# A change to a kernel

A Trainium2 kernel in raw Bass. Each change is traced through the code before it is run; then its result is given, and at the end why.

## The inputs

From the reference program:

~~~python
D_MODEL = 1024
BATCH = 1
SEQ = 512
DEPTH = 2
CHUNK = 64
Q_BLOCK = 128
EPS = 1e-6
GDN_WIDTH = D_MODEL // 2
GDN_HEAD_DIM = 128
GDN_HEADS = GDN_WIDTH // GDN_HEAD_DIM
CONV_K = 4
FOX_WIDTH = D_MODEL - GDN_WIDTH
FOX_HEAD_DIM = 64
FOX_HEADS = FOX_WIDTH // FOX_HEAD_DIM
MEM_TOKENS = 256
MEM_HEADS = 4
MEM_HEAD_DIM = D_MODEL // MEM_HEADS
PEER_HEADS = 8
PEER_KEYS = 128
PEER_EXPERTS = PEER_KEYS * PEER_KEYS
PEER_QDIM = 256
PEER_HALF = PEER_QDIM // 2
PEER_TOPK = 16
PEER_TOKEN_BLOCK = 128
IN_COLS = 3 * GDN_WIDTH + GDN_WIDTH + 2 * GDN_HEADS + 3 * FOX_WIDTH + FOX_HEADS
kernel_name = "hybrid_gdn_fox_peer_trunk"
_drawn_inputs = setup_inputs
def setup_inputs(seed: int = 0) -> dict:
    key = jax.random.key(seed)
    ks = jax.random.split(key, 26)
    nrm = jax.random.normal
    D = D_MODEL
    def gain(k, n):
        return 1.0 + 0.02 * nrm(k, (DEPTH, n), jnp.float32)
    dt = jnp.exp(jax.random.uniform(ks[5], (DEPTH, GDN_HEADS), jnp.float32,
                                    minval=np.log(1e-3), maxval=np.log(1e-1)))
    return {
        "x": nrm(ks[0], (BATCH, SEQ, D), jnp.float32),
        "mem": nrm(ks[1], (BATCH, MEM_TOKENS, D), jnp.float32),
        "mix_norm": gain(ks[2], D),
        "w_in": nrm(ks[3], (DEPTH, D, IN_COLS), jnp.float32) * D ** -0.5,
        "conv_w": nrm(ks[4], (DEPTH, CONV_K, 1, 3 * GDN_WIDTH), jnp.float32) * CONV_K ** -0.5,
        "a_log": jnp.log(jax.random.uniform(ks[6], (DEPTH, GDN_HEADS), jnp.float32, minval=1.0, maxval=16.0)),
        "dt_bias": dt + jnp.log(-jnp.expm1(-dt)),
        "gdn_out_norm": gain(ks[7], GDN_HEAD_DIM),
        "fox_q_norm": gain(ks[8], FOX_HEAD_DIM),
        "fox_k_norm": gain(ks[9], FOX_HEAD_DIM),
        "fox_f_bias": 2.0 + 0.5 * nrm(ks[10], (DEPTH, FOX_HEADS), jnp.float32),
        "w_out": nrm(ks[11], (DEPTH, D, D), jnp.float32) * D ** -0.5,
        "xattn_norm": gain(ks[12], D),
        "mem_norm": gain(ks[13], D),
        "w_mq": nrm(ks[14], (DEPTH, D, D), jnp.float32) * D ** -0.5,
        "w_mkv": nrm(ks[15], (DEPTH, D, 2 * D), jnp.float32) * D ** -0.5,
        "mq_norm": gain(ks[16], MEM_HEAD_DIM),
        "mk_norm": gain(ks[17], MEM_HEAD_DIM),
        "w_mo": nrm(ks[18], (DEPTH, D, D), jnp.float32) * D ** -0.5,
        "ffn_norm": gain(ks[19], D),
        "w_pq": nrm(ks[20], (DEPTH, D, PEER_HEADS * PEER_QDIM), jnp.float32) * D ** -0.5,
        "sub_keys": nrm(ks[21], (DEPTH, 2, PEER_HEADS, PEER_KEYS, PEER_HALF), jnp.float32) * PEER_HALF ** -0.5,
        "expert_u": nrm(ks[22], (DEPTH, PEER_EXPERTS, D), jnp.float32) * D ** -0.5,
        "expert_v": nrm(ks[23], (DEPTH, PEER_EXPERTS, D), jnp.float32) * PEER_HEADS ** -0.5,
    }
def setup_inputs(seed=0):
    import zlib
    import numpy as np
    out = dict(_drawn_inputs(seed))
    spreads = {}
    factors = {'xattn_norm': 3.627, 'mem_norm': 3.042, 'mq_norm': 3.55, 'mk_norm': 3.547}
    for name, (base, spread) in spreads.items():
        noise = np.random.default_rng([zlib.crc32(name.encode()), seed]).standard_normal(out[name].shape)
        drawn = base * np.exp(spread * noise) if base else spread * noise
        out[name] = __import__('jax').numpy.asarray(drawn.astype(out[name].dtype))
    for name, factor in factors.items():
        out[name] = (out[name] * factor).astype(out[name].dtype)
    return out
~~~

## The kernel

This version passes the check below. Parts that the changes do not touch are left out, as marked.

~~~python
import concourse.bass as bass
import numpy as np
from concourse import mybir
from contextlib import ExitStack
P = 128
D = 1024
SEQ = 512
DEPTH = 2
NT = SEQ // P
DC = D // P
CH = 64
GH = 4
# ... lines 13 to 17 left out
PH = 8
TOPK = 16
CONV_K = 4
NEXP_HI = 128
EPS = 1e-6
N_PAIRS = 11
PAIR_VS, PAIR_OUT, PAIR_MQ, PAIR_MK, PAIR_MV, PAIR_MO, PAIR_PQ = 3, 4, 5, 6, 7, 8, 9
WCHUNKS = 4
NEG = -1e30
# ... lines 27 to 34 stand in the diff
PC = {}
_at = 0
for _name, _n in (("mix", DC), ("xattn", DC), ("mem", DC), ("ffn", DC), ("conv", 12 * CONV_K), ("gdn_out", 1),
                  ("fox_q", 1), ("fox_k", 1), ("mq", 2), ("mk", 2), ("dt", GH), ("a_log", GH), ("f_bias", FH)):
    PC[_name] = _at
    _at += _n
# ... lines 41 to 43 left out
CC = {}
_at = 0
for _name, _n in (("ident", P), ("ones", P), ("tri_chunk", P), ("tri", P), ("strict", P),
                  ("level", LEVELS * P), ("causal", P), ("iota", P), ("row", 2 * NROW - 1), ("row2", 2 * NROW - 2), ("bias", 6)):
# ... lines 48 to 50 left out
def constants():
# ... lines 52 to 57 left out
    put("ident", np.eye(P))
# ... lines 59 to 65 left out
    put("iota", np.broadcast_to(b, (P, P)))
# ... lines 67 to 69 left out
    put("bias", np.broadcast_to(np.array([EPS, 0.0, 0.0, 0.0, 0.0, 0.0]), (P, 6)))
    put_rows = c[0:NROW, CC["bias"]:]
    put_rows[:, 1] = [1.0] * 8 + [1.0 / FD] * 16
    put_rows[:, 2] = [np.log(P ** -0.5)] * 4 + [0.0] * 4 + [np.log(FD ** -0.5)] * 8 + [0.0] * 8
    return c
def trunk_kernel(nc, x, mem, weights, params, consts, keys, expert_u, expert_v, out):
# ... lines 76 to 82 stand in the diff
    with ctx:
        def sb(name, shape, dt=f32):
            return ctx.enter_context(nc.sbuf_tensor(name, shape, dt))
        def sem(name):
            return ctx.enter_context(nc.semaphore(name))
        X = sb("X", [P, NT, D])
# ... lines 89 to 93 left out
        sb("arena", [P, ARENA])
        par = sb("par", [P, NPAR])
        cst = sb("cst", [P, NCONST])
        stats = sb("stats", [P, 256])
        PS = ctx.enter_context(nc.psum_tensor("PS", [P, 8, 512], f32))
        ident = cst[:, CC["ident"]:CC["ident"] + P]
# ... lines 100 to 104 left out
        iota = cst[:, CC["iota"]:CC["iota"] + P]
# ... lines 106 to 118 left out
        def area(name, offset, *dims, dt=f32):
            n = int(np.prod(dims))
            assert offset + n <= ARENA, (name, offset, dims)
            return nc.alloc_sbuf_tensor_at(name, [P, *dims], dt, offset=base + 4 * offset)[:]
        def area_r(name, offset, *dims):
            return area(name, offset, *dims, dt=f32r)
        def along(v, n):
            a = v.shape[1]
            return v.rearrange("p (a o) -> p a o", o=1).to_broadcast([P, a, n])
# ... lines 128 to 174 left out
        nmax = sb("nmax", [P, 32])
        rsum = sb("rsum", [P, 32])
        rinv = sb("rinv", [P, 32])
        crow_all = area("crow_all", 2 * 1024, FH, SEQ)
        fq_hi, fq_lo, fk_hi = (area_r(name, 24 * RW + i * 4 * SEQ, 4, SEQ) for i, name in enumerate(("fq_hi", "fq_lo", "fk_hi")))
        fk_lo = area_r("fk_lo", 24 * RW + 12 * SEQ + NT * 512, 4, SEQ)
        memx = area("memx", 0, MT, D)
        memT = area("memT", 2048, DC, MEM)
        mem_hi, mem_lo = area_r("mem_hi", 16384, DC, MEM), area_r("mem_lo", 2048, DC, MEM)
        qx = area("qx", 4096, DC, SEQ)
        kx = area("kx", 8192, DC, MEM)
        vx = area("vx", 10240, MT, D)
        xtmp = area("xtmp", 12288, 8, 512)
        h_hi, h_lo = area_r("h_hi", 0, DC, SEQ), area_r("h_lo", 4096, DC, SEQ)
# ... lines 189 to 191 left out
        hot_own = area("hot", 8192, 2, 2, HOT * P)
        def hot(t, s):
            return hot_own[:, s] if s < 2 else scores[:, t, (s - 2) * 2 * HOT * P:(s - 1) * 2 * HOT * P].rearrange("p (k n) -> p k n", k=2)
        u_raw = area("u_raw", 10240, 2, DC * P)
        u_hi, u_lo = area_r("u_hi", 12288, 2, DC * P), area_r("u_lo", 14336, 2, DC * P)
        act_ring = area("act_ring", 16384, 2, SEQ)
        picked = area("picked", 17408, 3, P)
        digitf = area("digitf", 17792, 2, P)
        digits = area("digits", 18048, 2, P, dt=u32)
        gstage = area("gstage", 26624, NEXP_HI, P)
        rest = area("rest", 43008, 4, P)
# ... lines 203 to 220 stand in the diff
        w_free = [sem("w_free0"), sem("w_free1")]
        layer_left, cleared, layer_entered = sem("layer_left"), sem("cleared"), sem("layer_entered")
        local = []
        def lsem(name):
            s = sem(name)
            local.append(s)
            return s
        stage_done = lsem("stage_done")
        rstd_ready, hn_ready, transposed, gained = lsem("rstd_ready"), lsem("hn_ready"), lsem("transposed"), lsem("gained")
        pad_zeroed, proj_done, raw_stored, conv_done = lsem("pad_zeroed"), lsem("proj_done"), lsem("raw_stored"), lsem("conv_done")
        softarg, softexp, gate_cols = lsem("softarg"), lsem("softexp"), lsem("gate_cols")
        sq_ready, ss_done, rs_ready, normed = lsem("sq_ready"), lsem("ss_done"), lsem("rs_ready"), lsem("normed")
        cums_done, cums_stored, cols_ready = lsem("cums_done"), lsem("cums_stored"), lsem("cols_ready")
        gb_done, gb_stored = lsem("gb_done"), lsem("gb_stored")
        kq_done, kq_used, diff_ready, decay_ready, mask_ready = (lsem("kq_done"), lsem("kq_used"), lsem("diff_ready"),
                                                                 lsem("decay_ready"), lsem("mask_ready"))
        eg_ready, qd_ready = lsem("eg_ready"), lsem("qd_ready")
        lev_ready, p_done, p_stored = lsem("lev_ready"), lsem("p_done"), lsem("p_stored")
        inv_done, inv_stored = lsem("inv_done"), lsem("inv_stored")
        uw_done = lsem("uw_done")
        ws_done, vnew_ready = lsem("ws_done"), lsem("vnew_ready")
        chunk_done, state_ready, o_stored = lsem("chunk_done"), lsem("state_ready"), lsem("o_stored")
        att_done, max_ready, exp_ready, prob_ready = lsem("att_done"), lsem("max_ready"), lsem("exp_ready"), lsem("prob_ready")
        pt_done, pt_stored, pv_done, o_ready = lsem("pt_done"), lsem("pt_stored"), lsem("pv_done"), lsem("o_ready")
        ot_done, ot_stored = lsem("ot_done"), lsem("ot_stored")
        crow_saved, crow_loaded = lsem("crow_saved"), lsem("crow_loaded")
        fqk_hi_ready = lsem("fqk_hi_ready")
        gemm_done = lsem("gemm_done")
        xg_done, xg_stored = lsem("xg_done"), lsem("xg_stored")
        sc_done, sc_stored = lsem("sc_done"), lsem("sc_stored")
        gate_diff, gate_exp, picks_ready, pickT_done, pickT_stored = (lsem("gate_diff"), lsem("gate_exp"), lsem("picks_ready"),
                                                                      lsem("pickT_done"), lsem("pickT_stored"))
        x_hi_ready, x_lo_ready = lsem("x_hi_ready"), lsem("x_lo_ready")
# ... lines 254 to 259 stand in the diff
        v_loaded = [lsem(f"v_loaded{r}") for r in range(QUAD)]
        gate_loaded = [lsem("gate_loaded0"), lsem("gate_loaded1")]
        saved_loaded = [lsem("saved_loaded0"), lsem("saved_loaded1")]
        uhi_ready, ulo_ready, vhi_ready, vlo_ready = lsem("uhi_ready"), lsem("ulo_ready"), lsem("vhi_ready"), lsem("vlo_ready")
        act_done, gelu_done, wt_ready, whi_ready, wlo_ready = (lsem("act_done"), lsem("gelu_done"), lsem("wt_ready"),
                                                               lsem("whi_ready"), lsem("wlo_ready"))
        tile_used, y_done = lsem("tile_used"), lsem("y_done")
# ... lines 267 to 279 left out
        def _(sp):
            sp.dma_start(X[:], x.rearrange("(t p) d -> p t d", p=P)).then_inc(x_loaded, 16)
            with nc.sync.Fori(0, DEPTH) as l:
                w_layer = weights[bass.ds(l, 1)].rearrange("l q s p n -> (l q) s p n")
                with nc.sync.Fori(0, N_PAIRS) as q:
                    for s in range(2):
                        sp.wait_ge(w_free[s], l * N_PAIRS + q + 1)
                        sp.dma_start(wring[:, s].rearrange("p c n -> p (c n)"),
                                     w_layer[bass.ds(q, 1), s].rearrange("q p n -> (q p) n")).then_inc(w_loaded[s], 16)
                u_layer = expert_u[bass.ds(l, 1)].rearrange("l i p n -> (l i) p n")
                v_layer = expert_v[bass.ds(l, 1)].rearrange("l (i p) n -> p (l i) n", p=P)
                def load_u(n, slot):
                    sp.wait_ge(uhi_ready, n + 1)
                    sp.wait_ge(ulo_ready, n + 1)
                    sp.dma_start(u_raw[:, slot], u_layer[bass.ds(n, 1)].rearrange("i p n -> (i p) n")).then_inc(u_loaded[slot], 16)
                sp.wait_ge(stage_done, 4 * (S_NORM3 + 1))
                with nc.sync.Fori(0, NEXP_HI // 2) as j:
                    for slot in range(2):
                        load_u(j * 2 + slot, slot)
# ... lines 299 to 310 stand in the diff
                for r in range(QUAD):
                    load_v(r, r)
                sp.wait_ge(stage_done, 4 * (S_PICK + 1))
                for slot in range(2):
                    sp.wait_ge(act_saved[slot], 16 * NEXP_HI // 2)
                def load_pair(g, ks):
                    for k in ks:
                        half, r = k // QUAD, k % QUAD
                        if r == 0:
                            sp.wait_ge(wt_ready, g * PAIR + (k + 4))
                            load_gated(g * 2 + half, half)
                        sp.wait_ge(vhi_ready, g * PAIR + (k + 1))
                        sp.wait_ge(vlo_ready, g * PAIR + (k + 1))
                        load_v(g * PAIR + k, r)
                load_pair(0, range(QUAD, PAIR))
                with nc.sync.Fori(1, NEXP_HI // PAIR) as g:
                    load_pair(g, range(PAIR))
                sp.wait_ge(stage_done, 4 * (S_PEER + 1))
                layer_end(sp, l)
            sp.dma_start(out.rearrange("(t p) d -> p t d", p=P), X[:]).then_inc(out_stored, 16)
            sp.wait_ge(out_stored, 16)
        @block.tensor
        def _(pe):
            mm = nc.tensor.matmul
# ... lines 335 to 378 left out
            def row_sums(base, lhsTs, squares):
                for i, lhsT in enumerate(lhsTs):
                    pe.wait_ge(sq_ready, base + i + 1)
                    mm(PS[0:NROW, 0, :], lhsT, squares[:, (base + i) % 2, :], start=i == 0, stop=i == len(lhsTs) - 1).then_inc(ss_done, 1)
# ... lines 383 to 393 left out
            with nc.tensor.Fori(0, DEPTH) as l:
                pe.sem_inc(act_done, 2)
                pe.sem_inc(spread_done, 4)
                pe.sem_inc(w_used, WCHUNKS)
                pe.sem_inc(tile_used, QUAD)
# ... lines 399 to 428 left out
                for h in range(GH):
# ... lines 430 to 432 left out
                    mm(PS[:, bank, :], sel(h, GH), row_T[0:GH, :], start=True, stop=True).then_inc(gb_done, 1)
# ... lines 434 to 586 left out
                for i in range(MH):
                    pe.wait_ge(normed, 20 + i + 1)
                    mm(PS[:, 2 + i % 4, 0:MEM], sel(i, NROW), xtmp[0:NROW, 5, 0:MEM], start=True, stop=True).then_inc(bc_done, 1)
# ... lines 590 to 634 left out
                for t in range(NT):
                    if t >= 2:
                        pe.wait_ge(sc_stored, t - 1)
                    for k in range(16):
                        last = mm(PS[:, 4 * (t % 2) + k // 4, (k % 4) * P:(k % 4 + 1) * P], qp[:, k, t * P:(t + 1) * P], keys_sb[:, k, :],
# ... lines 640 to 642 left out
                def expert_acts(n, slot):
                    pe.wait_ge(uhi_ready, n + 3)
                    pe.wait_ge(ulo_ready, n + 3)
                    pe.wait_ge(gelu_done, n + 1)
                    for c in range(DC):
                        cs = slice(c * P, (c + 1) * P)
                        last = parts_product(PS[:, slot, :], u_hi[:, slot, cs], u_lo[:, slot, cs], h_hi[:, c, :], h_lo[:, c, :],
# ... lines 650 to 668 stand in the diff
                                pe.wait_ge(hot_ready, step + 1)
# ... lines 670 to 676 stand in the diff
                    r = k % QUAD
                    pe.wait_ge(vhi_ready, g * PAIR + (k + 1 + QUAD))
# ... lines 679 to 685 stand in the diff
                        if final:
                            last.then_inc(y_done, 1)
                    if not final:
                        last.then_inc(tile_used, 1)
                n_pairs = NEXP_HI // PAIR
                for k in range(PAIR):
                    expert_values(0, k, k == 0, False)
                with nc.tensor.Fori(1, n_pairs - 1) as g:
                    for k in range(PAIR):
                        expert_values(g, k, False, False)
                for k in range(PAIR):
                    expert_values(n_pairs - 1, k, False, k == PAIR - 1)
# ... lines 698 to 700 left out
        def _(act):
# ... lines 702 to 706 left out
            def rstd(base, tiles):
                cols = slice(base, base + tiles)
                fn(rstd_col[:, cols], ss_col[:, cols], ACT.Ln, bias=eps_col, scale=1.0 / D)
                act.drain()
                fn(rstd_col[:, cols], rstd_col[:, cols], ACT.Exp, bias=zero_col, scale=-0.5).then_inc(rstd_ready, tiles)
# ... lines 712 to 733 left out
            with nc.scalar.Fori(0, DEPTH) as l:
                act.dma_start(par[:], params[bass.ds(l, 1)].rearrange("l p n -> (l p) n")).then_inc(par_loaded, 16)
# ... lines 736 to 739 left out
                act.sem_inc(vhi_ready, QUAD)
# ... lines 741 to 745 left out
                with nc.scalar.Fori(0, PAIR_VS) as q:
                    for s in range(2):
                        split_w(l, q, s, LATE)
                        split_w(l, q + s, 1 - s, EARLY)
                        for m in range(4):
                            b = s * 4 + m
                            act.wait_ge(proj_done, q * 8 + (b + 1))
                            fn(raw[:, bass.ds(q * 8 + b, 1), 3:RW].rearrange("p o n -> p (o n)"), PS[:, b, :], ACT.Copy).then_inc(raw_stored, 1)
# ... lines 754 to 799 left out
                for h in range(GH):
                    if h >= 2:
                        act.wait_ge(qd_ready, h - 1)
                    fn(tmp[:, 6 + h % 2, :], gb[:, h, :], ACT.Exp).then_inc(eg_ready, 1)
# ... lines 804 to 928 left out
                def gelu_saved(n, half_n, slot, first=False):
                    if not first:
                        act.wait_ge(act_saved[slot], half_n * 16)
                    gelu(n, slot)
                    act.wait_ge(gelu_done, n + 3)
                    act.dma_start(acts_dram[bass.ds(n, 1)].rearrange("i p n -> (i p) n"), act_ring[:, slot]).then_inc(act_saved[slot], 16)
                def acts_step(j, slot, first=False, final=False):
                    if not final:
                        split_u(j * 2 + (slot + 2), j + 1, slot)
                    gelu_saved(j * 2 + slot, j, slot, first)
                def gates_store(t, i):
                    n = NEXP_HI // GATE_CHUNKS
                    act.dma_start(gates_dram[t, :, bass.ds(i * n, n), :].rearrange("j i t -> j (i t)"),
                                  gstage[:, bass.ds(i * n, n), :].rearrange("j i t -> j (i t)")).then_inc(gates_out, 16)
                split_u(0, 0, 0)
                split_u(1, 0, 1)
                for t in range(NT):
# ... lines 946 to 966 stand in the diff
                    fn(pickT[:, 0:3, :].rearrange("p k n -> p (k n)"), PS[:, 4, 0:3 * P], ACT.Copy).then_inc(pickT_stored, 1)
                    acts_step(pairs - 1 + j0, 1)
                    if t:
                        act.wait_ge(gates_out, 16 * GATE_CHUNKS * t)
                    def spread_pair(j, final=False):
                        for slot in range(2):
                            acts_step(j + (j0 + pairs), slot, final=final)
                            for m in range(HOTS_PER_U):
                                ring = slot * HOTS_PER_U + m
                                step = j * (2 * HOTS_PER_U) + ring
# ... lines 977 to 983 stand in the diff
                        spread_pair(U_SPREAD // 2 - 1, final=True)
                    act.wait_ge(spread_stored, 2 + (t + 1) * HOTS)
                stage_end(act, l, S_PICK)
                with nc.scalar.Fori(0, NEXP_HI // PAIR) as g:
                    def split_v(k):
                        act.wait_ge(v_loaded[k % QUAD], g * 32 + 16 * (k // QUAD) + 16)
                        act.wait_ge(tile_used, g * PAIR + (k + 1))
                        fn(v_hi[:, k % QUAD, :], v_raw[:, k % QUAD, :], ACT.Copy).then_inc(vhi_ready, 1)
                    def split_gated(k):
                        act.wait_ge(wt_ready, g * PAIR + (k + 9))
                        act.wait_ge(tile_used, g * PAIR + (k + 1))
                        fn(g_hi[:, k % QUAD, :], wt_ring[:, k % 2, :], ACT.Copy).then_inc(whi_ready, 1)
                    for k in range(PAIR):
# ... lines 997 to 1001 left out
        def _(dve):
            v = nc.vector
            def norm(base, src, tiles, gain, dst):
                def evacuate(t):
                    k = base + t
                    dve.wait_ge(transposed, k + 1)
                    for half in range(2):
                        last = v.tensor_tensor(dst[:, 4 * half:4 * half + 4, t * P:(t + 1) * P], heads(2 * (k % 2) + half),
                                               along(par[:, PC[gain] + 4 * half:PC[gain] + 4 * half + 4], P), ALU.mult)
                    last.then_inc(gained, 1)
                for t in range(tiles):
# ... lines 1013 to 1016 left out
                    v.tensor_scalar(hn[:, k % 2, :], src[:, t, :], rstd_col[:, k:k + 1], None, ALU.mult).then_inc(hn_ready, 1)
# ... lines 1018 to 1020 left out
            def add_residual(base):
                for s in range(2):
                    for t in range(NT):
                        dve.wait_ge(gemm_done, base + s * NT + t + 1)
                        xs = X[:, t, s * 512:(s + 1) * 512]
                        v.tensor_tensor(xs, PS[:, s * NT + t, :], xs, ALU.add)
            def norm_items(base, items, apply, buf, between=None):
                for i, item in enumerate(items):
                    if i >= 2:
                        dve.wait_ge(ss_done, base + i - 1)
                    v.tensor_tensor(buf[:, (base + i) % 2, :], item, item, ALU.mult).then_inc(sq_ready, 1)
                if between is not None:
                    between()
                for i in range(len(items)):
                    dve.wait_ge(bc_done, base + i + 1)
                    apply(i, PS[:, 2 + i % 4, :])
            def split_x(x0, dst, src, hi, step=1):
                for i in range(DC // step):
                    cs = slice(i * step, (i + 1) * step)
# ... lines 1040 to 1045 stand in the diff
                dve.sem_inc(wt_ready, PAIR)
                dve.sem_inc(vlo_ready, QUAD)
                dve.sem_inc(wlo_ready, 2)
                norm(0, X, NT, "mix", hT)
                stage_end(dve, l, S_NORM1)
                split_x(XP_MIX, x_lo, hT, x_hi)
                dve.wait_ge(pad_zeroed, 1)
                with v.Fori(0, 12) as m:
                    dve.wait_ge(raw_stored, m + 9)
                    row = raw[:, bass.ds(m, 1), :].rearrange("p o n -> p (o n)")
                    dst = conv[:, bass.ds(m, 1), :].rearrange("p o n -> p (o n)")
                    def tap(j):
                        return par[:, bass.ds(m * CONV_K + PC["conv"] + j, 1)]
                    v.tensor_scalar(dst, row[:, 0:SEQ], tap(0), None, ALU.mult)
                    for j in range(1, CONV_K):
                        dve.drain()
                        last = v.scalar_tensor_tensor(dst, row[:, j:j + SEQ], tap(j), dst, ALU.mult, ALU.add)
# ... lines 1063 to 1066 left out
                v.tensor_tensor(small[:, :, 0:4], small[:, :, 0:4], dtb, ALU.add)
                v.tensor_tensor(small[:, :, 8:16], small[:, :, 8:16], fbb, ALU.add)
                dve.drain()
                v.tensor_scalar(small[:, :, 8:16], small[:, :, 8:16], -1.0, None, ALU.mult)
                dve.drain()
                v.scalar_tensor_tensor(soft[:, :, 0:4], small[:, :, 0:4], -1.0, small[:, :, 0:4], ALU.mult, ALU.max)
                v.scalar_tensor_tensor(soft[:, :, 8:16], small[:, :, 8:16], -1.0, small[:, :, 8:16], ALU.mult, ALU.max)
# ... lines 1074 to 1090 left out
                def apply_qk(i, rs):
                    x_i = qk_items[i]
                    if i < 8:
                        v.tensor_tensor(x_i, x_i, rs, ALU.mult).then_inc(normed, 1)
                    else:
                        v.scalar_tensor_tensor(x_i, x_i, pcol("fox_q" if i < 12 else "fox_k"), rs, ALU.mult, ALU.mult).then_inc(normed, 1)
# ... lines 1097 to 1147 left out
                for n in range(SEQ // CH):
# ... lines 1149 to 1151 left out
                    v.tensor_tensor(v_new[rows, n % 2, :], u_tok[rows, t, :], PS[rows, n % 2, :], ALU.subtract).then_inc(vnew_ready, 1)
# ... lines 1153 to 1161 left out
                def apply_o(i, rs):
                    v.scalar_tensor_tensor(yT[:, i, :], o_T[:, i, :], pcol("gdn_out"), rs, ALU.mult, ALU.mult)
                    dve.drain()
                    v.tensor_tensor(yT[:, i, :], yT[:, i, :], raw[:, 12 + i, 3:RW], ALU.mult).then_inc(normed, 1)
# ... lines 1166 to 1172 left out
                def fox_close(t):
# ... lines 1174 to 1178 left out
                    v.tensor_tensor(tmp[:, 4 + t % 2, :].rearrange("p (h n) -> p h n", n=FD),
                                    PS[:, 4 + t % 2, :].rearrange("p (h n) -> p h n", n=FD),
                                    along(rinv[:, t * FH:(t + 1) * FH], FD), ALU.mult).then_inc(o_ready, 1)
                dve.wait_ge(crow_loaded, 16)
                for i in range(NT * FH):
# ... lines 1184 to 1194 left out
                    v.tensor_reduce(nmax[:, i:i + 1], s_i[:, 0:n], AX.X, ALU.max, negate=True).then_inc(max_ready, 1)
# ... lines 1196 to 1209 left out
                def x_square(i):
# ... lines 1211 to 1215 left out
                    v.tensor_tensor(xtmp[:, 2 * (k % 2):2 * (k % 2) + 2, 0:n], src, src, ALU.mult).then_inc(sq_ready, 1)
# ... lines 1217 to 1227 left out
                def mem_normalise(i):
# ... lines 1229 to 1232 left out
                    v.tensor_scalar(p_i, p_i, rinv[:, i:i + 1], None, ALU.mult).then_inc(prob_ready, 1)
                for i in range(NT * MH):
# ... lines 1235 to 1237 left out
                    v.tensor_scalar(nmax[:, i:i + 1], nmax[:, i:i + 1], (2 * P) ** -0.5, None, ALU.mult).then_inc(max_ready, 1)
# ... lines 1239 to 1245 left out
                norm(2 * NT + MT, X, NT, "ffn", hT)
# ... lines 1247 to 1258 left out
                for t in range(NT):
# ... lines 1260 to 1263 left out
                    for h in range(PH):
                        v.tensor_tensor(cand.rearrange("p (a b) -> p a b", b=TOPK), along(top[:, 2 * h, :], TOPK),
                                        over(top[:, 2 * h + 1, :], TOPK), ALU.add)
                        dve.drain()
                        top16(cand, cand2, best[:, h, :], besti[:, h, :])
                    dve.drain()
# ... lines 1270 to 1277 stand in the diff
                    v.tensor_copy(digitf[:], digits[:])
                    dve.drain()
                    for side in range(2):
                        side_hot = scores[:, t, :].rearrange("p (k a) -> p k a", a=TOPK)
                        v.tensor_tensor(side_hot, along(digitf[:, side, :], TOPK), over(iota[:, 0:TOPK], P), ALU.is_equal)
                        dve.drain()
                        for h in range(PH):
                            v.tensor_tensor(side_hot[:, h * TOPK:(h + 1) * TOPK, :], side_hot[:, h * TOPK:(h + 1) * TOPK, :],
                                            over(topf[:, 2 * h + side, :], TOPK), ALU.mult)
                        dve.drain()
                        v.tensor_reduce(picked[:, side, :], side_hot, AX.X, ALU.add)
                        dve.drain()
                    dve.wait_ge(gate_exp, t + 1)
                    gate = picked[:, 2, :].rearrange("p (h k) -> p h k", k=TOPK)
                    v.tensor_reduce(rsum[:, 0:PH], gate, AX.X, ALU.add)
# ... lines 1293 to 1304 stand in the diff
                                v.tensor_scalar(hot(t, k)[:, 0, es], iota, hi_key, gate_col, ALU.is_equal, ALU.mult)
# ... lines 1306 to 1311 stand in the diff
                        if r == 0:
                            dve.wait_ge(gate_loaded[half], g * 16 + 16)
# ... lines 1314 to 1324 stand in the diff
                        v.tensor_tensor(g_lo[:, k % QUAD, :], wt_ring[:, k % 2, :], g_hi[:, k % QUAD, :].bitcast(f32), ALU.subtract).then_inc(wlo_ready, 1)
# ... lines 1326 to 1340 stand in the diff
        def _(pool):
            g = nc.gpsimd
            pool.wait_ge(const_loaded, 16)
            def split_w(q, s, cols=512):
                for c in range(DC):
                    pool.wait_ge(w_hi_ready, q * (2 * DC) + (s * DC + c + 1))
                    g.tensor_tensor(w_lo[:, c % WCHUNKS, 0:cols], wring[:, s, c, 0:cols], w_hi[:, c % WCHUNKS, 0:cols].bitcast(f32),
                                    ALU.subtract).then_inc(w_lo_ready, 1)
# ... lines 1349 to 1351 left out
            with g.Fori(0, DEPTH) as l:
# ... lines 1353 to 1355 left out
                with g.Fori(0, PAIR_VS) as q:
# ... lines 1357 to 1363 left out
                for t in range(NT):
# ... lines 1365 to 1367 left out
                    g.tensor_tensor(grid(5), over(strict, GH), along(beta[:, cols], P), ALU.mult)
# ... lines 1369 to 1375 left out
                for h in range(GH):
                    pool.wait_ge(eg_ready, h + 1)
                    g.tensor_tensor(qd[:, h, :], conv[:, h, :], tmp[:, 6 + h % 2, :], ALU.mult).then_inc(qd_ready, 1)
                stage_end(pool, l, S_KQ)
                for k in range(4 * LEVELS):
# ... lines 1381 to 1386 left out
                    g.tensor_tensor(tmp[:, k % 2, :].rearrange("p (h n) -> p h n", n=P),
                                    A[:, t, :].rearrange("p (h n) -> p h n", n=P), over(level(k // 4), GH), ALU.mult).then_inc(lev_ready, 1)
# ... lines 1389 to 1392 left out
                for k, pairs in ((S_OUT1, [PAIR_OUT]), (S_NORM2, []), (S_XPROJ, [PAIR_MQ, PAIR_MK, PAIR_MV]), (S_XNORM, []), (S_XATT, []),
                                 (S_OUT2, [PAIR_MO]), (S_NORM3, [])):
                    for q in pairs:
# ... lines 1396 to 1398 left out
                pool.dma_start(keys_sb.rearrange("p k n -> p (k n)"), keys[bass.ds(l, 1)].rearrange("l p n -> (l p) n")).then_inc(keys_loaded, 16)
# ... lines 1400 to 1402 left out
                def split_u(n, slot):
                    pool.wait_ge(uhi_ready, n + 3)
                    g.tensor_tensor(u_lo[:, slot, :], u_raw[:, slot, :], u_hi[:, slot, :].bitcast(f32), ALU.subtract).then_inc(ulo_ready, 1)
                for slot in range(2):
                    split_u(slot, slot)
                stage_end(pool, l, S_PQ)
                with g.Fori(1, NEXP_HI // 2) as j:
# ... lines 1410 to 1415 stand in the diff
                for s in local:
                    pool.sem_clear(s)
                pool.sem_inc(cleared, 1)
def kernel(**inputs):
    import numpy as _np
# ... lines 1421 to 1428 left out
    for l in range(DEPTH):
        w = a["w_in"][l]
        small = _np.zeros((D, 512), w.dtype)
# ... lines 1432 to 1460 left out
~~~

## The check

Each version is built for the chip and then run in the instruction-level simulator with its race detector on. The run must end, and the outputs must be finite and agree with the reference within bounds. A version can fail by a data race, a semaphore race, a deadlock, NaN or inf, wrong values, a read of memory that it has not written, or a refusal by the build. The simulator fills memory that was never written with NaN and refuses most reads of bytes that still belong to an earlier tile.

## Change 1, to the kernel above

~~~diff
--- before.py
+++ after.py
@@ -27,8 +27,12 @@
 HOT = 4
 HOTS = P // HOT
 GATE_CHUNKS = 4
-U_PER_T = NEXP_HI // NT
 U_SPREAD = 16
+U_PICK = 20
+U_FIRST = NEXP_HI - (NT - 1) * (U_PICK + U_SPREAD)
+NG = NT - 1
+GATHERS = 4
+N_SLOTS = P
 HOTS_PER_U = HOTS // U_SPREAD
 QUAD = 4
 PAIR = 2 * QUAD
@@ -76,7 +80,7 @@
     f32, u32 = mybir.dt.float32, mybir.dt.uint32
     ALU, ACT, AX = mybir.AluOpType, mybir.ActivationFunctionType, mybir.AxisListType
     f32r = mybir.dt.float32r
-    gates_dram = nc.dram_tensor("gates_dram", (NT - 1, P, NEXP_HI, P), f32, kind="Internal").ap()
+    gates_dram = nc.dram_tensor("gates_dram", (NG - 1, P, NEXP_HI, P), f32, kind="Internal").ap()
     crow_dram = nc.dram_tensor("crow_dram", (FH, SEQ), f32, kind="Internal").ap()
     acts_dram = nc.dram_tensor("acts_dram", (NEXP_HI, P, SEQ), f32, kind="Internal").ap()
     ctx = ExitStack()
@@ -203,18 +207,26 @@
         cand = area("cand", 43520, 2 * P)
         cand2 = area("cand2", 43776, 2 * P)
         v_hi, v_lo = area_r("v_hi", 0, QUAD, D), area_r("v_lo", 4096, QUAD, D)
-        g_hi, g_lo = area_r("g_hi", 8192, QUAD, SEQ), area_r("g_lo", 10240, QUAD, SEQ)
-        wt_ring = area("wt_ring", 12288, 2, SEQ)
+        g_hi, g_lo = area_r("g_hi", 8192, QUAD, NG * P), area_r("g_lo", 9728, QUAD, NG * P)
+        wt_ring = area("wt_ring", 11264, 2, NG * P)
         v_raw = area("v_raw", 18432, QUAD, D)
-        saved_ring = [area("saved0", 22528, QUAD, SEQ), area("saved1", 13312, QUAD, SEQ)]
-        gate_ring = [area("gates0", 43008, NT - 1, QUAD * P), area("gates1", 15360, NT - 1, QUAD * P)]
+        saved_ring = [area("saved0", 22528, QUAD, NG * P), area("saved1", 12032, QUAD, NG * P)]
+        gate_ring = [area("gates0", 43008, NG - 1, QUAD * P), area("gates1", 13568, NG - 1, QUAD * P)]
+        v_rows = [area(f"v_row{r}", at, D) for r, at in enumerate((14592, 15616, 16640, 24576))]
+        act0 = area("act0", 24064, N_SLOTS)
+        w0 = area("w0", 24192, N_SLOTS)
         top = sb("top", [P, 16, TOPK])
         topi = sb("topi", [P, 16, TOPK], u32)
         topf = sb("topf", [P, 16, TOPK])
         best = sb("best", [P, PH, TOPK])
         besti = sb("besti", [P, PH, TOPK], u32)
         pickT = sb("pickT", [P, 3, P])
-        print("REMAIN", nc.sbuf_bytes_remaining)
+        gate0 = sb("gate0", [P, N_SLOTS])
+        row_index = sb("row_index", [P, N_SLOTS], u32)
+        places = sb("places", [P, 2])
+        own_place, layer_rows = places[:, 0:1], places[:, 1:2]
+        act_index = area("act_index", 24320, N_SLOTS, dt=u32)
+        place_f = area("place_f", 24448, N_SLOTS)
         x_loaded, const_loaded, out_stored = sem("x_loaded"), sem("const_loaded"), sem("out_stored")
         par_loaded, mem_loaded, keys_loaded = sem("par_loaded"), sem("mem_loaded"), sem("keys_loaded")
         w_loaded = [sem("w_loaded0"), sem("w_loaded1")]
@@ -254,6 +266,9 @@
         w_hi_ready, w_lo_ready, w_used = lsem("w_hi_ready"), lsem("w_lo_ready"), lsem("w_used")
         hot_ready, spread_done, spread_stored = lsem("hot_ready"), lsem("spread_done"), lsem("spread_stored")
         bc_done = lsem("bc_done")
+        index_ready, macs_done = lsem("index_ready"), lsem("macs_done")
+        act_gathered = [lsem("act_gathered0"), lsem("act_gathered1")]
+        row_gathered = [lsem(f"row_gathered{r}") for r in range(GATHERS)]
         gates_out = lsem("gates_out")
         act_saved = [lsem("act_saved0"), lsem("act_saved1")]
         u_loaded = [lsem("u_loaded0"), lsem("u_loaded1")]
@@ -299,12 +314,12 @@
                 gates_by_row = gates_dram.rearrange("t p i c -> p t (i c)")
                 def load_gated(quad, half):
                     sp.dma_start(gate_ring[half], gates_by_row[:, :, bass.ds(quad * (QUAD * P), QUAD * P)]).then_inc(gate_loaded[half], 16)
-                    sp.dma_start(saved_ring[half], acts_dram[bass.ds(quad * QUAD, QUAD)].rearrange("i p n -> p i n")).then_inc(saved_loaded[half], 16)
+                    sp.dma_start(saved_ring[half], acts_dram[bass.ds(quad * QUAD, QUAD), :, P:SEQ].rearrange("i p n -> p i n")).then_inc(saved_loaded[half], 16)
                 def load_v(n, r):
                     sp.dma_start(v_raw[:, r], v_layer[:, bass.ds(n, 1), :].rearrange("p o n -> p (o n)")).then_inc(v_loaded[r], 16)
-                sp.wait_ge(picks_ready, NT)
-                sp.wait_ge(spread_done, 4 + (NT - 1) * HOTS)
-                sp.wait_ge(gates_out, 16 * GATE_CHUNKS * (NT - 1))
+                sp.wait_ge(picks_ready, NG)
+                sp.wait_ge(spread_done, 4 + (NG - 1) * HOTS)
+                sp.wait_ge(gates_out, 16 * GATE_CHUNKS * (NG - 1))
                 for slot in range(2):
                     sp.wait_ge(act_saved[slot], 16 * QUAD // 2)
                 load_gated(0, 0)
@@ -650,19 +665,23 @@
                                              c == 0, c == DC - 1)
                     last.then_inc(act_done, 1)
                 pe.wait_ge(sc_stored, NT - 1)
-                for t in range(NT):
-                    with nc.tensor.Fori(0, (U_PER_T - U_SPREAD) // 2 - 1) as j:
+                with nc.tensor.Fori(0, U_FIRST // 2) as j:
+                    for slot in range(2):
+                        expert_acts(j * 2 + slot, slot)
+                for t in range(NG):
+                    u0 = U_FIRST + t * (U_PICK + U_SPREAD)
+                    with nc.tensor.Fori(0, U_PICK // 2 - 1) as j:
                         for slot in range(2):
-                            expert_acts(j * 2 + (t * U_PER_T + slot), slot)
-                    expert_acts((t + 1) * U_PER_T - U_SPREAD - 2, 0)
+                            expert_acts(j * 2 + (u0 + slot), slot)
+                    expert_acts(u0 + U_PICK - 2, 0)
                     pe.wait_ge(picks_ready, t + 1)
                     for k in range(3):
                         last = nc.tensor.transpose(PS[:, 4, k * P:(k + 1) * P], picked[:, k, :], ident)
                     last.then_inc(pickT_done, 1)
-                    expert_acts((t + 1) * U_PER_T - U_SPREAD - 1, 1)
+                    expert_acts(u0 + U_PICK - 1, 1)
                     with nc.tensor.Fori(0, U_SPREAD // 2) as j:
                         for slot in range(2):
-                            expert_acts(j * 2 + ((t + 1) * U_PER_T - U_SPREAD + slot), slot)
+                            expert_acts(j * 2 + (u0 + U_PICK + slot), slot)
                             for m in range(HOTS_PER_U):
                                 ring = slot * HOTS_PER_U + m
                                 step = j * (2 * HOTS_PER_U) + (t * HOTS + ring)
@@ -670,7 +689,7 @@
                                 pe.wait_ge(spread_stored, step + 1)
                                 for e in range(HOT):
                                     es = slice(e * P, (e + 1) * P)
-                                    last = mm(PS[:, 5 + ring % 2, es], hot(t, ring % 4)[:, 1, es], hot(t, ring % 4)[:, 0, es], start=True, stop=True)
+                                    last = mm(PS[:, 5 + ring % 2, es], hot(t + 1, ring % 4)[:, 1, es], hot(t + 1, ring % 4)[:, 0, es], start=True, stop=True)
                                 last.then_inc(spread_done, 1)
                 stage_end(pe, l, S_PICK)
                 def expert_values(g, k, first, final):
@@ -679,7 +698,7 @@
                     pe.wait_ge(whi_ready, g * PAIR + (k + 1))
                     pe.wait_ge(vlo_ready, g * PAIR + (k + 1 + QUAD))
                     pe.wait_ge(wlo_ready, g * PAIR + (k + 3))
-                    for i in range(2 * NT):
+                    for i in range(2 * NG):
                         t, half = i // 2, i % 2
                         ts, hs = slice(t * P, (t + 1) * P), slice(half * 512, (half + 1) * 512)
                         last = parts_product(PS[:, i, :], g_hi[:, r, ts], g_lo[:, r, ts], v_hi[:, r, hs], v_lo[:, r, hs], first, final)
@@ -946,21 +965,27 @@
                     act.wait_ge(sc_done, t + 1)
                     fn(scores[:, t, :], PS[:, 4 * (t % 2):4 * (t % 2) + 4, :].rearrange("p b n -> p (b n)"), ACT.Copy).then_inc(sc_stored, 1)
                 stage_end(act, l, S_PQ)
-                for t in range(NT):
-                    j0 = t * U_PER_T // 2
-                    pairs = (U_PER_T - U_SPREAD) // 2
-                    if t == 0:
-                        for slot in range(2):
-                            acts_step(0, slot, first=True)
-                    else:
+                for slot in range(2):
+                    acts_step(0, slot, first=True)
+                with nc.scalar.Fori(1, U_FIRST // 2 - 1) as j:
+                    for slot in range(2):
+                        acts_step(j, slot)
+                act.wait_ge(gate_diff, 1)
+                fn(picked[:, 2, :], picked[:, 2, :], ACT.Exp).then_inc(gate_exp, 1)
+                for slot in range(2):
+                    acts_step(U_FIRST // 2 - 1, slot)
+                for t in range(NG):
+                    j0 = (U_FIRST + t * (U_PICK + U_SPREAD)) // 2
+                    pairs = U_PICK // 2
+                    if t:
                         with nc.scalar.Fori(0, GATE_CHUNKS) as j:
                             gates_store(t - 1, j)
                             for slot in range(2):
                                 acts_step(j + j0, slot)
-                    with nc.scalar.Fori(GATE_CHUNKS if t else 1, pairs - 1) as j:
+                    with nc.scalar.Fori(GATE_CHUNKS if t else 0, pairs - 1) as j:
                         for slot in range(2):
                             acts_step(j + j0, slot)
-                    act.wait_ge(gate_diff, t + 1)
+                    act.wait_ge(gate_diff, t + 2)
                     fn(picked[:, 2, :], picked[:, 2, :], ACT.Exp).then_inc(gate_exp, 1)
                     acts_step(pairs - 1 + j0, 0)
                     act.wait_ge(pickT_done, t + 1)
@@ -977,7 +1002,7 @@
                                 act.wait_ge(spread_done, step + (t * HOTS + 5))
                                 fn(gstage[:, :, bass.ds(step * HOT, HOT)],
                                    PS[:, 5 + ring % 2, :].rearrange("p (e i) -> p i e", i=P), ACT.Copy).then_inc(spread_stored, 1)
-                    last_pair = t == NT - 1
+                    last_pair = t == NG - 1
                     with nc.scalar.Fori(0, U_SPREAD // 2 - last_pair) as j:
                         spread_pair(j)
                     if last_pair:
@@ -1040,6 +1065,11 @@
                     dve.wait_ge(x_hi_ready, x0 + i + 1)
                     v.tensor_tensor(dst[:, cs, :], src[:, cs, :], hi[:, cs, :].bitcast(f32), ALU.subtract).then_inc(x_lo_ready, 1)
             dve.wait_ge(const_loaded, 16)
+            v.tensor_tensor(gate0[:], ident, iota, ALU.mult)
+            v.memset(layer_rows, 0.0)
+            dve.drain()
+            v.tensor_reduce(own_place, gate0[:], AX.X, ALU.add)
+            dve.drain()
             dve.wait_ge(x_loaded, 16)
             with nc.vector.Fori(0, DEPTH) as l:
                 dve.wait_ge(par_loaded, l * 16 + 16)
@@ -1270,8 +1300,8 @@
                     flat = besti[:].rearrange("p h k -> p (h k)")
                     v.tensor_scalar(digits[:, 0, :], flat, 4, None, ALU.logical_shift_right)
                     v.tensor_scalar(digits[:, 1, :], flat, 15, None, ALU.bitwise_and)
-                    if t:
-                        dve.wait_ge(pickT_done, t)
+                    if t >= 2:
+                        dve.wait_ge(pickT_done, t - 1)
                     v.tensor_tensor(picked[:, 2, :].rearrange("p (h k) -> p h k", k=TOPK), best[:],
                                     best[:, :, 0:1].to_broadcast([P, PH, TOPK]), ALU.subtract)
                     dve.drain().then_inc(gate_diff, 1)
@@ -1293,12 +1323,19 @@
                     dve.drain()
                     v.reciprocal(rinv[:, 0:PH], rsum[:, 0:PH])
                     dve.drain()
+                    if t == 0:
+                        v.tensor_tensor(gate0.rearrange("p (h k) -> p h k", k=TOPK), gate, along(rinv[:, 0:PH], TOPK), ALU.mult)
+                        v.scalar_tensor_tensor(digitf[:, 0, :], picked[:, 0, :], float(P), picked[:, 1, :], ALU.mult, ALU.add)
+                        dve.drain()
+                        v.tensor_scalar(row_index[:], digitf[:, 0, :], layer_rows, None, ALU.add)
+                        dve.drain().then_inc(index_ready, 1)
+                        continue
                     v.tensor_tensor(gate, gate, along(rinv[:, 0:PH], TOPK), ALU.mult)
                     dve.drain().then_inc(picks_ready, 1)
-                    dve.wait_ge(pickT_stored, t + 1)
+                    dve.wait_ge(pickT_stored, t)
                     with v.Fori(0, HOTS // 4) as j:
                         for k in range(4):
-                            dve.wait_ge(spread_done, j * 4 + (t * HOTS + k + 1))
+                            dve.wait_ge(spread_done, j * 4 + ((t - 1) * HOTS + k + 1))
                             for e in range(HOT):
                                 es = slice(e * P, (e + 1) * P)
                                 hi_key, lo_key, gate_col = (pickT[:, r, bass.ds(j * (4 * HOT) + k * HOT + e, 1)] for r in range(3))
@@ -1306,6 +1343,12 @@
                                 last = v.tensor_scalar(hot(t, k)[:, 1, es], iota, lo_key, None, ALU.is_equal)
                             last.then_inc(hot_ready, 1)
                 stage_end(dve, l, S_PICK)
+                v.tensor_copy(place_f[:], row_index[:])
+                dve.drain()
+                v.tensor_scalar(place_f[:], place_f[:], layer_rows, float(SEQ), ALU.subtract, ALU.mult)
+                dve.drain()
+                v.tensor_scalar(act_index[:], place_f[:], own_place, None, ALU.add)
+                dve.drain().then_inc(index_ready, 1)
                 with v.Fori(0, NEXP_HI // PAIR) as g:
                     def gated_acts(k):
                         half, r = k // QUAD, k % QUAD
@@ -1314,11 +1357,11 @@
                             dve.wait_ge(saved_loaded[half], g * 16 + 16)
                         dve.wait_ge(wlo_ready, g * PAIR + (k + 1))
                         wt, saved = wt_ring[:, k % 2, :], saved_ring[half][:, r, :]
-                        last = (NT - 1) * P
+                        last = (NG - 1) * P
                         v.tensor_tensor(wt[:, 0:last].rearrange("p (t c) -> p t c", c=P),
                                         saved[:, 0:last].rearrange("p (t c) -> p t c", c=P),
                                         gate_ring[half][:, :, r * P:(r + 1) * P], ALU.mult)
-                        v.tensor_tensor(wt[:, last:SEQ], saved[:, last:SEQ],
+                        v.tensor_tensor(wt[:, last:NG * P], saved[:, last:NG * P],
                                         gstage[:, bass.ds(g * PAIR + k, 1), :].rearrange("p o c -> p (o c)"), ALU.mult).then_inc(wt_ready, 1)
                     def low_part(k):
                         dve.wait_ge(whi_ready, g * PAIR + (k + 1))
@@ -1326,15 +1369,29 @@
                     def low_values(k):
                         dve.wait_ge(vhi_ready, g * PAIR + (k + 1 + QUAD))
                         v.tensor_tensor(v_lo[:, k % QUAD, :], v_raw[:, k % QUAD, :], v_hi[:, k % QUAD, :].bitcast(f32), ALU.subtract).then_inc(vlo_ready, 1)
+                    def gathered_value(k):
+                        r = k % GATHERS
+                        dve.drain()
+                        dve.wait_ge(row_gathered[r], g * (16 * PAIR // GATHERS) + 16 * (k // GATHERS + 1))
+                        v.scalar_tensor_tensor(X[:, 0, :], v_rows[r][:], w0[:, bass.ds(g * PAIR + k, 1)], X[:, 0, :],
+                                               ALU.mult, ALU.add).then_inc(macs_done, 1)
+                    def gathered_weights(half):
+                        slots = bass.ds(g * PAIR + half * PAIR // 2, PAIR // 2)
+                        dve.wait_ge(act_gathered[half], g * (16 * PAIR // 2) + 16 * PAIR // 2)
+                        v.tensor_tensor(w0[:, slots], act0[:, slots], gate0[:, slots], ALU.mult)
                     for k in range(PAIR):
                         gated_acts(k)
                         low_values(k)
                         low_part(k)
-                for i in range(2 * NT):
-                    t, half = i // 2, i % 2
+                        if k % (PAIR // 2) == 0:
+                            gathered_weights(k // (PAIR // 2))
+                        gathered_value(k)
+                for i in range(2 * NG):
+                    t, half = i // 2 + 1, i % 2
                     dve.wait_ge(y_done, i + 1)
                     xs = X[:, t, half * 512:(half + 1) * 512]
                     v.tensor_tensor(xs, PS[:, i, :], xs, ALU.add)
+                v.tensor_scalar(layer_rows, layer_rows, float(NEXP_HI * P), None, ALU.add)
                 stage_end(dve, l, S_PEER)
                 layer_end(dve, l)
         @block.gpsimd
@@ -1410,6 +1467,25 @@
                     for slot in range(2):
                         split_u(j * 2 + slot, slot)
                 stage_end(pool, l, S_PICK)
+                def gather_acts(half_group):
+                    for k in range(half_group * (PAIR // 2), (half_group + 1) * (PAIR // 2)):
+                        g.indirect_dma_start(act0[:, k:k + 1], None, acts_by_place,
+                                             bass.IndirectOffsetOnAxis(act_index[:, k:k + 1], 0)).then_inc(act_gathered[half_group % 2], 16)
+                def gather_row(k):
+                    if k >= GATHERS:
+                        pool.wait_ge(macs_done, k - GATHERS + 1)
+                    g.indirect_dma_start(v_rows[k % GATHERS][:], None, value_rows,
+                                         bass.IndirectOffsetOnAxis(row_index[:, k:k + 1], 0)).then_inc(row_gathered[k % GATHERS], 16)
+                value_rows = expert_v.rearrange("l e d -> (l e) d")
+                acts_by_place = acts_dram.rearrange("i p (n o) -> (i p n) o", o=1)
+                for slot in range(2):
+                    pool.wait_ge(act_saved[slot], 16 * NEXP_HI // 2)
+                pool.wait_ge(index_ready, 2)
+                gather_acts(0)
+                for k in range(N_SLOTS):
+                    gather_row(k)
+                    if k % (PAIR // 2) == 0 and k + PAIR // 2 < N_SLOTS:
+                        gather_acts(k // (PAIR // 2) + 1)
                 stage_end(pool, l, S_PEER)
                 pool.wait_ge(layer_left, 4 * l + 4)
                 pool.sem_inc(layer_entered, 1)
~~~

### Trace

1. Hunks in order.
 - Constants: `U_PICK` = 20, `U_FIRST` = 128 - 3*36 = 20, `NG` = 3, `N_SLOTS` = 128.
 - `gates_dram`: two tiles.
 - Arena: rings narrowed to 384 columns; new `v_rows`, `act0`, `w0`, `act_index`, `place_f`; new `gate0`, `row_index`, `places`.
 - Semaphores: new `index_ready`, `macs_done`, `act_gathered`, `row_gathered`.
 - SP: counts use `NG`; `acts_dram` read from column `P`.
 - PE: a first u loop, then three tiles; `hot(t + 1, ..)`; six value banks.
 - ACT: the same schedule; `gate_diff` shifted by one.
 - DVE: place constants; tile 0 leaves with `continue`; indices, `gathered_weights`, `gathered_value`; residual for tiles 1 to 3; `layer_rows` grows.
 - Pool: gathers.

2. Arena in words. `g_hi` 8192-9728, `g_lo` to 11264, `wt_ring` to 12032, saved1 to 13568, gates1 to 14592, v_row0 to 15616, v_row1 to 16640, v_row2 to 17664. Then `v_raw` 18432-22528, saved0 to 24064, `act0` to 24192, `w0` to 24320, `act_index` to 24448, `place_f` to 24576, v_row3 to 25600, `gstage` from 26624, gates0 43008-44032. No two that live during S_PEER overlap.

3. v_row0 to v_row2 cover most of `u_lo`, `act_ring` and part of `picked`; v_row3 lies where `hot(3, 2)` should sit, since `scores` appears to fill 18432-26624. Pool issues its gathers only after `stage_end(pool, l, S_PICK)`, both `act_saved` waits at 16*64 = 1024, and `index_ready` 2, which DVE raises after its own S_PICK end. `stage_end`'s body is left out; this step takes it to hold Pool back until PE is done. The `act_ring` stores are covered by the 1024.

4. Does the early SP load hit live data? `load_gated(0, 0)` writes saved0 (`scores` tile 2) and gates0 (over `rest`, `cand`, `cand2`). It waits `picks_ready` 3, reached at DVE t=3 after the last candidate work, and `spread_done` 4+64 = 68, so PE's t=0 and t=1, reading hot(1) and hot(2), are finished. `gates_out` 128 equals two tiles times four chunks times 16. Closed.

5. Expert counts. PE: n 0-19, then u0 = 20, 56, 92; each has 18 in the loop, then u0+18, u0+19, then 16; the last is 127. ACT: j=0, then 1..8, then 9; t=0 has j0=10: 10..18, 19, then spread 20..27; t=1 has j0=28: 28..31 with gates, 32..36, 37, 38..45; t=2 has j0=46 and ends at 63 with `final=True`. Each slot gets 64 stores, matching 1024.

6. Can the gate chain stall? DVE t=0 raises `gate_diff` 1; ACT's first Exp waits for 1 and gives `gate_exp` 1. That needs nothing from PE's picks. DVE t=1 raises 2; ACT t=0 waits `t + 2` = 2. DVE then raises `picks_ready` 1, PE transposes, ACT raises `pickT_stored` 1, and DVE waits `pickT_stored, t` = 1. At t=2 DVE waits `pickT_done` 1 before rewriting `picked[:, 2]`; at t=1 no PE read came before. Hot step at DVE t=1, j=0, k=0 waits `spread_done` 1, met by PE's opening increment of 4. Last: j=7, k=3, t=3 waits 28+64+4 = 96, that is 92 finished steps, four slots back. Closed.

7. Could tile 0's private values be wrong? `picked[:, 0]` holds the high key and `picked[:, 1]` the low key, the roles used by `hi_key` and `lo_key`. The sum 128*hi+lo goes through `layer_rows` into `row_index`, at most 32767. `gate0` is the Exp gate times `rinv`. `gate0` also serves earlier as scratch for ident*iota, reduced into `own_place` with drains on both sides, and `layer_rows` is memset first. `act_index` is expert*512+p, at most 8388223, below the 2^24 bound the Trainium skill gives for exactness on VectorE. `acts_dram[i, p, n]` flattened gives (i*128+p)*512+n, and tile 0's tokens are n = partition. This matches.

8. Gather semaphores. The Trainium skill warns that DMAs in flight on one semaphore can fill each other's counts. Does `act_gathered[0]` mix h=0 and h=2? h=2 follows row 4 in Pool's order, and row 4 waits `macs_done` 1; that comes from `gathered_value(0)`, after `gathered_weights(0)` waited for 64. h=3 follows row 8, waiting `macs_done` 5, after `gathered_weights(1)`. So one batch of four is outstanding per semaphore, always waited at its full total: 64 at g=0, 1024 at g=15. Totals: 16 batches each. Not mixed.

9. `row_gathered[r]`: row k+4 is issued after `macs_done` k+1, so one DMA per semaphore is in flight and `v_rows` is read before it is rewritten. DVE waits at g=0, k=0: 16; k=4: 32; g=15, k=7: 480+32 = 512, and 32 rows*16 = 512.

10. Deadlock between Pool and DVE? Rows 0-3 need no macs; h=1 is issued after row 0, before DVE's k=4 needs it. h=2, needed at k=8, follows row 4, needing macs 1. DVE's `gated_acts` still gets `wlo_ready` credit from itself. At the end row 127 waits for 124. No cycle.

11. DVE neighbours: `gathered_value` opens with `dve.drain()`, so the `w0` write and the former X accumulation have finished before the next read; the Trainium skill says the implicit pipe flush alone would not cover it. X tile 0 is no longer touched by the residual loop, and tiles 1 to 3 take banks 0-5, one `y_done` per bank. `layer_rows` += 16384 comes after its last reader.

12. Widths: `gates0` gives [P, 2, 128] against `saved[:, 0:256]`; columns 256-384 take `gstage`, tile 3, left there by the last spread. `gates_store(t - 1)` fills indices 0 and 1 only. PE's t=0..2 columns map to X tiles 1..3.

13. Operands: gathers issue from GpSimd, where indirect DMAs belong; outputs are SBUF, sources DRAM, offsets u32 per partition. Gathers read `acts_dram` after every store is counted. New local semaphores go through `lsem`, so the layer clear covers them; DVE has waited for every gather by then. `gate0.rearrange` is called on the tensor itself, a form the language allows. SBUF outside the arena grows by 1032 bytes; ARENA and several allocations are left out, so the total cannot be formed.

14. No fault is established. The riskiest access is the four-slot `v_rows` ring filled by indirect DMA; `pool.wait_ge(macs_done, k - GATHERS + 1)` orders it. What remains is space or a builder objection in unseen lines. The forecast is a pass.

Verdict before the run: it passes the check (chance of passing: 82 in 100).

### Result

The version deadlocked.

~~~text
DeadlockException: Deadlock detected!
simulate(): machine quiescent with 5 timeline(s) still parked — deadlock:
  The program has branches, so an instruction said to be still to come may never run.
  Core 0: PL is stuck at I-11593 (DMACopy, kernel.py:1477): it waits for descriptor-ring space: Sem187 is 448 and must be >= 1472.
  Core 0: DVE is stuck at I-12456 (FusedRegOps, just before kernel.py:1376): row_gathered1 (Sem189) is 208 and must be >= 224. PL I-11231 (DMACopy, kernel.py:1477) adds 16 on each pass of its loop, and PL is stuck in that loop at I-11593; 31 more instructions would add to it.
  Core 0: SP is stuck at I-12243 (FusedRegOps, just before kernel.py:319): vlo_ready (Sem208) is 58 and must be >= 59. DVE I-7326 (EventSemaphore, just before kernel.py:1042) adds 4 on each pass of its loop, and DVE is stuck in that loop at I-12456; 8 more instructions would add to it.
  Core 0: PE is stuck at I-5045 (EventSemaphore, just before kernel.py:361): whi_ready (Sem212) is 54 and must be >= 55. ACT I-7222 (Activation, kernel.py:1020) adds 1 on each pass of its loop, and ACT is stuck in that loop at I-7283; 7 more instructions would add to it.
  Core 0: ACT is stuck at I-7283 (EventSemaphore, just before kernel.py:1020): wt_ready (Sem211) is 62 and must be >= 63. DVE I-7325 (EventSemaphore, just before kernel.py:1042) adds 8 on each pass of its loop, and DVE is stuck in that loop at I-12456; 8 more instructions would add to it.
~~~

## Trying a fix

Pool's row gather waits for descriptor-ring space, on Sem187. row_gathered1 is Sem189, and the `lsem` order makes Sem187 act_gathered1. Its 448 is 28 gathers: odd batches 1 to 13, all landed. One layer brings it only to 64*16 = 1024, and 1472 is 1024 + 448. So the stall is likely in the second layer: the ring's bookkeeping counts on from the first, while `pool.sem_clear(s)` has reset the semaphore. DVE then lacks row 53 (224 = 14*16), and ACT, PE and SP wait behind DVE. The change set this off by making the gather semaphores with `lsem`. All six must keep their counts across layers, and DVE's two waits must add the layer's share. row_gathered has the same slip.

~~~diff
--- before.py
+++ after.py
@@ -268,6 +268,6 @@
         bc_done = lsem("bc_done")
         index_ready, macs_done = lsem("index_ready"), lsem("macs_done")
-        act_gathered = [lsem("act_gathered0"), lsem("act_gathered1")]
-        row_gathered = [lsem(f"row_gathered{r}") for r in range(GATHERS)]
+        act_gathered = [sem("act_gathered0"), sem("act_gathered1")]
+        row_gathered = [sem(f"row_gathered{r}") for r in range(GATHERS)]
         gates_out = lsem("gates_out")
         act_saved = [lsem("act_saved0"), lsem("act_saved1")]
@@ -1373,10 +1373,10 @@
                         r = k % GATHERS
                         dve.drain()
-                        dve.wait_ge(row_gathered[r], g * (16 * PAIR // GATHERS) + 16 * (k // GATHERS + 1))
+                        dve.wait_ge(row_gathered[r], l * (16 * N_SLOTS // GATHERS) + g * (16 * PAIR // GATHERS) + 16 * (k // GATHERS + 1))
                         v.scalar_tensor_tensor(X[:, 0, :], v_rows[r][:], w0[:, bass.ds(g * PAIR + k, 1)], X[:, 0, :],
                                                ALU.mult, ALU.add).then_inc(macs_done, 1)
                     def gathered_weights(half):
                         slots = bass.ds(g * PAIR + half * PAIR // 2, PAIR // 2)
-                        dve.wait_ge(act_gathered[half], g * (16 * PAIR // 2) + 16 * PAIR // 2)
+                        dve.wait_ge(act_gathered[half], l * (16 * N_SLOTS // 2) + g * (16 * PAIR // 2) + 16 * PAIR // 2)
                         v.tensor_tensor(w0[:, slots], act0[:, slots], gate0[:, slots], ALU.mult)
                     for k in range(PAIR):
~~~

The six counts now run on: 1024 per layer on each act_gathered, 512 on each row_gathered, ending at 2048 and 1024. DVE's waits add exactly those shares, so the ring's 1472 is reached. Pool still issues layer two's gathers only after `layer_left`, so no increment slips in before the first layer's waits. The number of semaphores is unchanged. The main risk is a value error or race that the stall hid late in the second layer. Chance of passing: 86 in 100.

The patched version passed the check.

The run confirms that counts carried across layers end the stall and that nothing hidden behind it fails the check; it was not on a chip. The patch cures the fault: the gathers and their overlap stay, nothing is given up, and no wait is added. Making them with `sem` excludes these six semaphores from the `for s in local:` clear. The `row_gathered` lines were not tested alone, so the run does not show that they had to change too.

## Why change 1 failed

The deciding rule follows from the message's counts and the run of the patch: ring space for Pool's DMAs is reckoned by completion counts that run on through a semaphore clear. Before the change, Pool's printed load of `keys_sb` incremented `keys_loaded`, made with `sem` and so outside the clear. Why the ring first runs short where it does depends on a capacity that is not printed. Whether a chip would hang is unclear (not run).

The trace in hindsight. Step 13 went wrong: "New local semaphores go through `lsem`, so the layer clear covers them". The clear was taken as a safeguard; nothing asked whether anything besides DVE's waits relies on those counts. Step 10, "No cycle", considered only explicit waits, and steps 8 and 9, right within one layer, recounted no second one. Step 14's "What remains is space or a builder objection in unseen lines" was wrong as well: the clear that set off the stall is printed.

The printed code offered a contrast: the cleared semaphores whose DMAs are printed, such as `u_loaded`, belong to SP or ACT queues. The new code adds 256 indirect DMAs per layer on Pool, where the Trainium skill places descriptors in rings in an SBUF carveout. Following the counts into a second trip of the layer loop would have raised the question; the message's counts answer it.

To carry over. When a change adds DMAs issued from GpSimd, check whether their completion semaphores are cleared while more such DMAs are still to come, as between two layers here: this simulator's descriptor-ring wait keeps counting across the clear.
